# A change to a kernel

A Trainium2 kernel in raw Bass. Each change is traced through the code before it is run; then its result is given, and at the end why.

## The inputs

From the reference program:

~~~python
D_MODEL = 1024
BATCH = 1
SEQ = 1024
DEPTH = 1
DEC_BATCH = 8
DEC_SEQ = 8
PAST_LEN = 4096
PAGE_SIZE = 128
HEAD_DIM = 64
W_A = D_MODEL // 2
W_B = D_MODEL // 4
W_C = D_MODEL // 4
W_MIX = W_A + W_B + W_C
H_A = W_A // HEAD_DIM
KV_A = 2
REP_A = H_A // KV_A
Q_COLS = H_A * HEAD_DIM
KV_COLS = KV_A * HEAD_DIM
L_CMP = 32
SEL_BLOCK = 64
TOP_K = 16
N_LOCAL_FORCED = 2
FORCE_SCORE = 1.0e4
WINDOW = 512
WIN_QBLK = 128
SEL_QBLK = 64
CONV_B = 31
GN_GROUPS = 4
CONV_C = 4
LRU_BLOCKS = 4
LRU_BW = W_C // LRU_BLOCKS
LRU_C = 8.0
NUM_BUCKETS = 32
MAX_DISTANCE = 128
SM_SCALE = HEAD_DIM ** -0.5
EPS = 1e-6
NEG = -1e30
_SIZES = (Q_COLS, KV_COLS, KV_COLS, KV_COLS, KV_COLS, KV_COLS, KV_COLS, 3 * H_A, W_A, 2 * W_B, W_B, W_C, W_C)
D_IN = Q_COLS + 6 * KV_COLS + 3 * H_A + W_A + 3 * W_B + 2 * W_C
kernel_name = 'hymba_nsa_conformer_rglru_step'
~~~

The reference program's inputs, by name, type and shape:

~~~text
x_prompt: float32 [1, 1024, 1024]
x_sample: float32 [8, 8, 1024]
cache_cmp_k: float32 [1, 320, 128, 2, 64]
cache_cmp_v: float32 [1, 320, 128, 2, 64]
cache_sel_k: float32 [1, 320, 128, 2, 64]
cache_sel_v: float32 [1, 320, 128, 2, 64]
cache_win_k: float32 [1, 8, 512, 2, 64]
cache_win_v: float32 [1, 8, 512, 2, 64]
state_conv_b: float32 [1, 8, 30, 256]
state_conv_c: float32 [1, 8, 3, 256]
state_rglru: float32 [1, 8, 256]
page_table: int32 [8, 32]
rel_bias: float32 [32, 8]
g_pre: float32 [1, 1024]
g_post: float32 [1, 1024]
w_in: float32 [1, 1024, 3096]
w_out: float32 [1, 1024, 1024]
w_cmp_k: float32 [1, 32, 64]
w_cmp_v: float32 [1, 32, 64]
conv_b_w: float32 [1, 31, 256]
conv_b_b: float32 [1, 256]
gn_gain: float32 [1, 256]
gn_bias: float32 [1, 256]
w_pw_b: float32 [1, 256, 256]
conv_c_w: float32 [1, 4, 256]
conv_c_b: float32 [1, 256]
w_lru_a: float32 [1, 4, 64, 64]
b_lru_a: float32 [1, 256]
w_lru_x: float32 [1, 4, 64, 64]
b_lru_x: float32 [1, 256]
lru_lambda: float32 [1, 256]
~~~

## The kernel

This version passes the check below. Parts that the changes do not touch are left out, as marked.

~~~python
from contextlib import ExitStack
import numpy as np
import concourse.bass as bass
from concourse import mybir
F32 = mybir.dt.float32
I32 = mybir.dt.int32
ALU = mybir.AluOpType
ACT = mybir.ActivationFunctionType
X = mybir.AxisListType.X
P = 128
D = 1024
T = 1024
NB = 8
DS = 8
S = NB * DS
TOK = T + S
NT = T // P
KD = D // P
HD = 64
G = 2
R = 4
# ... lines 22 to 25 left out
WIN = 512
# ... lines 27 to 57 left out
BIAS_AT, NBIAS = columns(BIAS_COLS)
# ... lines 59 to 112 left out
    row = p % Q
# ... lines 114 to 118 left out
    row = np.arange(P)
# ... lines 120 to 127 left out
def program(nc, dram, outs, scratch):
    with ExitStack() as ctx:
        def sb(name, shape, dt=F32):
# ... lines 131 to 138 left out
        MAIN = sb("main", [P, total])
        def main(name, n=None, off=0):
# ... lines 141 to 161 left out
        ident = c_("ident")
# ... lines 163 to 191 left out
        def bank(b, n=1):
            return PS[:, 512 * b:512 * (b + n)]
# ... lines 194 to 212 left out
        st_sb, so_out, out_done = sem("st_sb"), sem("so_out"), sem("out_done")
        scan_done = sem("scan_done")
        gate_done, gates_sb = sem("gate_done"), sem("gates_sb")
        SEM = {}
# ... lines 217 to 226 left out
        first, total_mail = columns(counts)
# ... lines 228 to 252 left out
        def sp_states(sp):
            sp.dma_start(outs[15][0, :, 0:CB_W - 1 - DS, :], dram["state_conv_b"][:, DS:, :]).then_inc(out_done, 16)
            sp.wait_ge(st_sb, 1)
            sp.dma_start(outs[16][0, 0], so[0:3, 2, :]).then_inc(so_out, 16)
            for b in range(NB):
                sp.dma_start(outs[17][0, b], so[b * DS + DS - 3:(b + 1) * DS, 3, :]).then_inc(so_out, 16)
            sp.wait_ge(st_sb, 2)
            sp.dma_start(outs[18][0], so[0:1, 4, :]).then_inc(so_out, 16)
            sp.dma_start(outs[19][0], so[1:1 + NB, 4, :]).then_inc(so_out, 16)
            sp.wait_ge(st_sb, 3)
            sp.dma_start(outs[14][0, 0], so[0:CB_W - 1, 0, :]).then_inc(so_out, 16)
            sp.dma_start(outs[15][0, :, CB_W - 1 - DS:, :], so[0:S, 1, :]).then_inc(so_out, 16)
# ... lines 265 to 271 left out
        def pool_compress(pool):
            pool.wait_ge(rows_ready, 1)
            pool.wait_ge(ld_x[8], 16)
            for n in range(2 * NB):
                src = dram["cmp_k"] if n < NB else dram["cmp_v"]
                if n == NB:
                    pool.wait_ge(k_compressed, 1)
                    pool.dma_start(wcmp, dram["w_cmp_v"].to_broadcast([P, L_CMP * HD])).then_inc(ld_wcmp_v, 16)
# ... lines 280 to 284 left out
        def act_startup(act):
# ... lines 286 to 290 left out
            def loads():
# ... lines 292 to 296 left out
                act.dma_start(wcmp, dram["w_cmp_k"].to_broadcast([P, L_CMP * HD])).then_inc(ld_wcmp, 16)
# ... lines 298 to 313 left out
        def act_tables(act):
# ... lines 315 to 318 left out
            act.activation(ext_c[:, :, :, 0:CC_W - 1], b[:, 384:432].rearrange("p (c b t) -> p c b t", c=2, b=NB), ACT.Copy).then_inc(startup_evac, 1)
            act.activation(h0[:, :, :], b[:, 432:448].rearrange("p (c b) -> p c b", c=2), ACT.Copy).then_inc(startup_evac, 1)
            act.activation(strip[0:H, :], b[0:H, 0:SKEW], ACT.Copy, scale=-1.0).then_inc(startup_evac, 1)
            act.activation(cbias[:, :, 24:32], b[:, 448:512].rearrange("p (x h) -> p h x", h=H), ACT.Copy).then_inc(startup_evac, 1)
# ... lines 323 to 326 left out
            act.activation(ext_b[:, 0, :, 0:CB_W - 1], b[:, 0:240].rearrange("p (b t) -> p b t", b=NB), ACT.Copy).then_inc(startup_evac, 1)
            act.activation(ext_b[:, 1, :, 0:CB_W - 1], b[:, 240:480].rearrange("p (b t) -> p b t", b=NB), ACT.Copy).then_inc(startup_evac, 1)
            act.wait_ge(startup_evac, 6)
            act.drain().then_inc(taken[(M_TB + 1) % 2], 1)
        def act_decode_tables(act):
            posted(act, M_DB)
            act.activation(dec_bias[:, 0:NBIAS - WIN], mail_bank(M_DB)[:, 0:NBIAS - WIN], ACT.Copy).then_inc(taken[M_DB % 2], 1)
            posted(act, M_DB + 1)
            act.activation(dec_bias[:, NBIAS - WIN:], mail_bank(M_DB + 1), ACT.Copy).then_inc(taken[(M_DB + 1) % 2], 1)
        def act_project(act, n, s0=0, s1=2):
            n0, n1 = CHUNKS[0][1], CHUNKS[1][1]
            for s in range(s0, s1):
                o = proj[:, 2 * PORDER[n] + s, :]
                act.wait_ge(proj_ps[s], n + 1)
                act.activation(o[:, 0:n0], bank(3 * s)[:, 0:n0], ACT.Copy)
                act.activation(o[:, n0:].rearrange("p (c n) -> p c n", c=2),
                               bank(3 * s + 1, 2).rearrange("p (c n) -> p c n", c=2)[:, :, 0:n1], ACT.Copy)
                act.drain().then_inc(proj_sb[s], 1)
# ... lines 345 to 405 left out
        def act_last_states(act):
            posted(act, M_H)
            act.activation(so[0:1 + NB, 4, :], mail_bank(M_H)[0:1 + NB, 0:256], ACT.Copy).then_inc(taken[M_H % 2], 1)
            act.wait_ge(taken[M_H % 2], M_H // 2 + 1)
            act.drain().then_inc(st_sb, 1)
        def act_branch_gates(act):
            for j, (t0, n) in enumerate(CHUNKS):
                posted(act, M_G + j)
                act.activation(gates_t[:, t0:t0 + n], mail_bank(M_G + j)[:, 0:n], ACT.Copy).then_inc(taken[(M_G + j) % 2], 1)
# ... lines 415 to 449 left out
        def dve_startup(dve):
            dve.wait_ge(ld_par, 16)
            def square(n):
                rows = P if n < NT else S
                dve.wait_ge(sq_done, n + 1)
                dve.tensor_scalar(rstd[0:rows, n:n + 1], ssq[0:rows, n:n + 1], 1.0 / D, EPS, ALU.mult, ALU.add).then_inc(mean_sq, 1)
# ... lines 456 to 461 left out
            def evac(n):
                w = P if n < NT else S
                for h in range(2):
                    m = 2 * n + h
                    dve.wait_ge(x_turned, m + 1)
                    src = bank(6 + m % 2).rearrange("p (k t) -> p k t", k=4)[:, :, 0:w]
                    g = p_("g_pre", 4 * h, 4).rearrange("p (k o) -> p k o", o=1).to_broadcast([P, 4, w])
                    dve.tensor_tensor(xT[:, 4 * h:4 * h + 4, n * P:n * P + w], src, g, ALU.mult).then_inc(xt_done, 1)
# ... lines 470 to 476 left out
        def dve_compress(dve, a0, a1):
            w = wcmp.rearrange("p (j d) -> p j d", j=L_CMP)
            for a in range(a0, a1):
# ... lines 480 to 491 left out
                dve.tensor_tensor(half[:, h, :], stage[:, h, 0:P], stage[:, h, P:2 * P], ALU.add).then_inc(stage_free[h], 1)
# ... lines 493 to 533 left out
        def dve_softplus(dve):
            dve.wait_ge(a_done, 1)
            dve.tensor_scalar(spl[:, 4:6], spl[:, 2:4], 1.0, None, ALU.add).then_inc(th_done, 1)
# ... lines 537 to 570 left out
        def dve_scan(dve):
            for c in range(2):
# ... lines 573 to 581 left out
                dve.tensor_tensor_scan(th, a, iu, 0.0, ALU.mult, ALU.add).then_inc(h_done, 1)
# ... lines 583 to 596 left out
        def dve_var(dve, k0, k1):
            for k, (c, t0, n) in list(enumerate(CC))[k0:k1]:
# ... lines 599 to 601 left out
                dve.tensor_scalar(v, mail_bank(m)[:, 0:n], EPS, None, ALU.add).then_inc(taken[m % 2], 1)
# ... lines 603 to 619 left out
        def pe_tables(pe):
# ... lines 621 to 634 left out
            for c in range(2):
                for a in range(2):
                    last = pe.transpose(b[:, 240 * c + 120 * a:240 * c + 120 * (a + 1)],
                                        states[0:120, 256 * a + c * P:256 * a + (c + 1) * P], ident[0:120, 0:120])
            post(pe, M_TB + 1, last)
        def pe_decode_table(pe, h):
            m, first, n = ((M_DB, 0, NBIAS - WIN), (M_DB + 1, NBIAS - WIN, WIN))[h]
            bank_free(pe, m)
            b = mail_bank(m)[:, 0:n]
            pe.matmul(b, oh[0:DS, OH_TOK:OH_TOK + P], oh[0:DS, OH_MASK + first:OH_MASK + first + n], start=True, stop=False)
            for v in range(2):
                a = OH_BIAS + v * NBIAS + first
                last = pe.matmul(b, tok_tab[:, v, :], oh[:, a:a + n], start=False, stop=(v == 1))
            post(pe, m, last)
        def pe_startup(pe):
            pe.wait_ge(ld_cst, 16)
            def turn(n):
                pe.wait_ge(x_scaled, n + 1)
                rows = P if n < NT else S
                for h in range(2):
# ... lines 655 to 657 left out
                    for k in range(4):
                        kk = 4 * h + k
                        last = pe.transpose(bank(6 + m % 2)[:, k * P:k * P + rows], xn[0:rows, n, kk * P:(kk + 1) * P], ident[0:rows, 0:rows])
# ... lines 661 to 695 left out
        def pe_states_c(pe):
# ... lines 697 to 700 left out
            for c in range(2):
                x = proj[:, XC + c, :]
                pe.transpose(b[0:3, c * P:(c + 1) * P], x[:, T - 3:T], ident)
                last = pe.transpose(b[0:S, 256 + c * P:256 + (c + 1) * P], x[:, T:], ident)
            post(pe, M_STC, last)
        def pe_states_b(pe):
# ... lines 707 to 709 left out
            for c in range(2):
                pe.transpose(b[0:CB_W - 1, c * P:(c + 1) * P], uu[c][:, T - CB_W + 1:T], ident)
                last = pe.transpose(b[0:S, 256 + c * P:256 + (c + 1) * P], uu[c][:, T:], ident)
            post(pe, M_STB, last)
        def pe_gates(pe, k0, k1):
            if k0 == 0:
                pe.wait_ge(ld_wbc, 16)
                pe.wait_ge(uc_done, 1)
            for k, (c, t0, n) in list(enumerate(CC + CC))[k0:k1]:
# ... lines 719 to 721 left out
        def pe_mean(pe, k0, k1):
            pe.wait_ge(conv_done, 2)
            for k, (c, t0, n) in list(enumerate(CC))[k0:k1]:
# ... lines 725 to 727 left out
        def pe_var(pe, k0, k1):
            for k, (c, t0, n) in list(enumerate(CC))[k0:k1]:
# ... lines 730 to 741 left out
        def pe_last_states(pe):
# ... lines 743 to 745 left out
            for c in range(2):
                last = pe.transpose(mail_bank(m)[0:1 + NB, c * P:(c + 1) * P], i_gate[c][:, T - 1::DS], ident)
            post(pe, m, last)
        def pe_branch_gates(pe):
            pe.wait_ge(ld_wc, 16)
            pe.wait_ge(pads_done, 2)
            for j, (t0, n) in enumerate(CHUNKS):
# ... lines 753 to 759 left out
        def pe_turn_gates(pe):
            bank_free(pe, M_GT)
            pe.wait_ge(gates_sb, 3)
            for n in range(NT + 1):
                w = P if n < NT else S
# ... lines 765 to 771 left out
        oraw = carve(X0 + 2 * 9 * P, 2 * 4 * 512).rearrange("p (b c n) -> p b c n", b=2, c=4)
        a1 = X0 + 6 * 9 * P
        ptc = carve(a1, NT * G * P).rearrange("p (i g q) -> p i g q", i=NT, g=G)
        prob = carve(a1 + 2048, 4 * 512).rearrange("p (b g n) -> p b g n", b=2, g=G)
        probt = carve(a1 + 4096, 4 * 512).rearrange("p (b g n) -> p b g n", b=2, g=G)
        vb = carve(a1 + 6144, R * P).rearrange("p (r c) -> p r c", r=R)
        oo = carve(a1 + 6656, 2 * R * P).rearrange("p (b n) -> p b n", b=2)
# ... lines 779 to 822 left out
        names = """bc_done nat_ps nat_sb nat_out kc_ready vb_ready cmp_max cmp_exp cmp_p cmp_pt_ps cmp_pt kct_sb
            qbd_ready dc_sub dc_exp dc_pair dc_p ld_sel topk_done vnt_ready za_silu
            s_ps s_max p_sb t_ps t_sb pv_ps side_ps side_sb o_sb2 stat_gap stat_exp w_ready mixing oz
# ... lines 826 to 836 left out
        def pe_natural(pe):
            wait_projections(pe)
            for n in range(9):
                w = P if n < NT else S
# ... lines 841 to 843 left out
                for s, c in enumerate(NAT):
                    last = pe.transpose(b[0:w, s * P:(s + 1) * P], proj[:, c, n * P:n * P + w], ident)
                last.then_inc(SEM["nat_ps"], 1)
        def act_natural(act):
            for n in range(9):
                w = P if n < NT else S
                act.wait_ge(SEM["nat_ps"], n + 1)
                o, i = nat[0:w, :, n, :], bank(2 * (n % 2), 2)[0:w, 0:6 * P].rearrange("p (s c) -> p s c", s=6)
                act.activation(o, i, ACT.Copy).then_inc(SEM["nat_sb"], 1)
        def wait_natural(eng):
            eng.wait_ge(SEM["nat_sb"], 9)
        def sp_natural(sp):
            for k, key in enumerate(("win_k", "win_v")):
                sp.dma_start(outs[11 + 2 * k][0, :, 0:WIN - DS].rearrange("b w g d -> b w (g d)"), dram[key][:, DS:, :]).then_inc(out_done, 16)
            wait_natural(sp)
            for s, o in ((2, 2), (3, 4), (4, 6), (0, 8)):
                sp.dma_start(outs[o][0, 0].rearrange("(n p) g d -> p n (g d)", p=P), nat[:, s, 0:NT, :]).then_inc(SEM["nat_out"], 16)
                sp.dma_start(outs[o + 1][0].rearrange("b t g d -> (b t) (g d)"), nat[0:S, s, 8, :]).then_inc(SEM["nat_out"], 16)
            for s, o in ((5, 10), (1, 12)):
                sp.dma_start(outs[o][0, 0].rearrange("(n p) g d -> p n (g d)", p=P), nat[:, s, NT - WIN // P:NT, :]).then_inc(SEM["nat_out"], 16)
                sp.dma_start(outs[o + 1][0, :, WIN - DS:].rearrange("b t g d -> b t (g d)"), nat[0:S, s, 8, :]).then_inc(SEM["nat_out"], 16)
        def dve_prompt_blocks(dve):
            wait_projections(dve, 8)
            q = proj[:, QT:QT + R, :]
            dve.tensor_scalar(q[:, :, 0:T], q[:, :, 0:T], -HD ** -0.5, None, ALU.mult)
            dve.tensor_scalar(q[:, :, T:], q[:, :, T:], HD ** -0.5, None, ALU.mult)
            dve.memset(kcb, 0.0)
            for k, (c, w) in enumerate(((KC, "wk"), (VC, "wv"))):
# ... lines 872 to 876 left out
                dve.tensor_reduce(kcs[:, k, :], prod, X, ALU.add)
            dve.drain()
            for g in range(G):
                dve.tensor_scalar(kcb[g * HD:(g + 1) * HD, g * 32:(g + 1) * 32], kcs[g * HD:(g + 1) * HD, 0, :], -1.0, None, ALU.mult)
            dve.tensor_copy(vc4.rearrange("p (r n) -> p r n", r=R), kcs[:, 1:2, :].to_broadcast([P, R, 32]))
            dve.drain().then_inc(SEM["kc_ready"], 1)
        def pe_prompt_blocks(pe):
            pe.wait_ge(SEM["kc_ready"], 1)
            bank_free(pe, M_VC)
            post(pe, M_VC, pe.transpose(mail_bank(M_VC)[:, 0:P], vc4, ident))
        def pe_prompt_scores(pe, m):
            bank_free(pe, m)
            s = mail_bank(m).rearrange("p (i r n) -> p i r n", i=2, r=R)
            for j in range(2):
                i = 2 * (m - M_PC) + j
                for r in range(R):
                    last = pe.matmul(s[:, j, r, :], proj[:, QT + r, i * P:(i + 1) * P], kcb, start=True, stop=True)
            post(pe, m, last)
        def act_prompt_values(act):
            posted(act, M_VC)
            act.activation(vct, mail_bank(M_VC)[:, 0:P], ACT.Copy).then_inc(taken[M_VC % 2], 1)
        def dve_prompt_scores(dve, m):
            o = sc.rearrange("p (i g r n) -> p i g r n", i=NT, r=R, g=G)
            posted(dve, m)
            for j in range(2):
                i = 2 * (m - M_PC) + j
                s = mail_bank(m)[:, j * 256:(j + 1) * 256].rearrange("p (r g n) -> p g r n", r=R, g=G)
                b = cbias[:, :, 28 - 4 * i:60 - 4 * i].rearrange("p (g r) n -> p g r n", g=G)
                last = dve.tensor_tensor(o[:, i], s, b, ALU.add)
# ... lines 906 to 916 left out
        def dve_prompt_norm(dve):
# ... lines 918 to 920 left out
            dve.tensor_reduce(lc, rows, X, ALU.add)
# ... lines 922 to 933 left out
        def pe_prompt_turn(pe):
            pe.wait_ge(SEM["cmp_p"], 1)
            wait_natural(pe)
            for k in range(2 * NT):
                last = pe.transpose(bank(0, 4)[:, k * P:(k + 1) * P], sc[:, k * P:(k + 1) * P], ident)
            last.then_inc(SEM["cmp_pt_ps"], 1)
        def act_prompt_turn(act):
            act.wait_ge(SEM["cmp_pt_ps"], 1)
            flat = ptc.rearrange("p i g q -> p (i g q)")
            for h in range(2):
                act.activation(flat[:, h * T:(h + 1) * T], bank(2 * h, 2), ACT.Copy)
# ... lines 945 to 950 left out
        def pe_decode_keys(pe):
            pe.wait_ge(k_compressed, 1)
            for m in range(M_KT, M_KT + 2):
                bank_free(pe, m)
                for b in range(4):
                    last = pe.transpose(mail_bank(m)[:, b * P:(b + 1) * P], kcn[:, 4 * (m - M_KT) + b, :], ident)
                post(pe, m, last)
        def act_decode_keys(act):
            act.wait_ge(SEM["kc_ready"], 1)
            for m in range(M_KT, M_KT + 2):
                posted(act, m)
                act.activation(kct[:, (m - M_KT) * 512:(m - M_KT + 1) * 512], mail_bank(m), ACT.Copy).then_inc(taken[m % 2], 1)
            act.wait_ge(taken[m % 2], m // 2 + 1)
            act.drain().then_inc(SEM["kct_sb"], 1)
        def dve_decode_queries(dve):
# ... lines 966 to 968 left out
            for g in range(G):
                rows = slice(g * HD, (g + 1) * HD)
                for r in range(R):
                    dve.tensor_copy(qbd[rows].rearrange("p b (g t r) -> p b g t r", g=G, r=R)[:, :, g, :, r],
                                    proj[rows, QT + r, T:].rearrange("p (b t) -> p b t", b=NB))
            dve.drain().then_inc(SEM["qbd_ready"], 1)
        def dve_new_values(dve):
            wait_projections(dve, 10)
            for k, c in enumerate((VS, VW)):
# ... lines 978 to 997 left out
        def dve_decode_scores(dve):
# ... lines 999 to 1002 left out
            dve.tensor_reduce(gd[:, :, :].rearrange("p a b -> p (a b)"), gtmp[:, :, :], X, ALU.add)
# ... lines 1004 to 1006 left out
            dve.tensor_tensor(scd, mail_bank(M_DC).rearrange("p (a n) -> p a n", a=4), bias, ALU.add).then_inc(taken[M_DC % 2], 1)
# ... lines 1008 to 1011 left out
        def dve_decode_norm(dve):
            spread = lambda x: x.rearrange("p (a o) -> p a o", o=1).to_broadcast([P, 4, P])
            dve.wait_ge(SEM["dc_exp"], 1)
            dve.tensor_reduce(sm[:, 4:8], scd, X, ALU.add)
# ... lines 1016 to 1021 left out
            dve.tensor_tensor(pair4, two[:, :, :, 0], two[:, :, :, 1], ALU.add).then_inc(SEM["dc_pair"], 1)
            dve.drain()
            dve.tensor_tensor(scd, scd, spread(gd[:, :, 0]), ALU.mult).then_inc(SEM["dc_p"], 1)
        def act_decode_exp(act):
            act.wait_ge(SEM["dc_sub"], 1)
            act.activation(scd, scd, ACT.Exp).then_inc(SEM["dc_exp"], 1)
        def pe_importance(pe):
# ... lines 1029 to 1035 left out
            for pr in range(4):
                last = pe.transpose(mail_bank(M_DPT)[:, pr * P:(pr + 1) * P], scd[:, pr, :], ident)
# ... lines 1038 to 1050 left out
        def act_decode_turn(act):
            act.wait_ge(SEM["cmp_max"], 1)
            posted(act, M_DPT)
            act.activation(ptd, mail_bank(M_DPT), ACT.Copy).then_inc(taken[M_DPT % 2], 1)
        def pe_masks(pe):
# ... lines 1056 to 1061 left out
            for h in range(2):
                m = M_VN + h
                bank_free(pe, m)
                for b in range(4):
                    last = pe.transpose(mail_bank(m)[0:2 * DS, b * P:(b + 1) * P], vnt[:, (4 * h + b) * 2 * DS:(4 * h + b + 1) * 2 * DS], ident)
                post(pe, m, last)
        def act_masks(act):
            posted(act, M_MASK)
            act.activation(halves, mail_bank(M_MASK)[:, 0:4 * NBLK], ACT.Copy).then_inc(taken[M_MASK % 2], 1)
            for h in range(2):
                posted(act, M_VN + h)
                act.activation(vn[0:2 * DS, h * 512:(h + 1) * 512], mail_bank(M_VN + h)[0:2 * DS, :], ACT.Copy).then_inc(taken[(M_VN + h) % 2], 1)
        BIG = 3e38
        STEPS, TILE_STEPS, TILE_PARTS, PARTS = [], {}, {}, []
        ORDER = list(range(NT - 1, -1, -1))
        for i in ORDER:
            first_step = len(STEPS)
            if i < 4:
# ... lines 1080 to 1114 stand in the diff
            dve.memset(vb, 0.0)
            dve.wait_ge(taken[M_VC % 2], M_VC // 2 + 1)
            dve.drain()
            for r in range(R):
                dve.tensor_copy(vb[32 * r:32 * r + 32, r, :], vct[32 * r:32 * r + 32, :])
            dve.drain().then_inc(SEM["vb_ready"], 1)
        def act_pairs(act):
            def evac(k):
                for g in range(G):
                    n = width(k)
# ... lines 1125 to 1131 stand in the diff
                    act.wait_ge(SEM["s_max"], 2 * k + g + 1)
                    for h in range(heads):
                        u = c * 8 + (r0 + h) * 2 + g
                        last = act.activation(prob[:, k % 2, g, h * nk_ * P:(h + 1) * nk_ * P], score_set(k, g)[:, h * nk_ * P:(h + 1) * nk_ * P],
                                              ACT.Exp, scale=-1.0, bias=peaks_p[:, i % 2, u:u + 1], accum_out=sums[:, i % 2, u:u + 1])
                    last.then_inc(SEM["p_sb"], 1)
# ... lines 1138 to 1150 stand in the diff
                i, c, br, k0, nk_, kind, r0, heads = STEPS[k]
                n = width(k)
                dve.wait_ge(SEM["s_ps"], k + 1)
                for g in range(G):
                    s = score_set(k, g)[:, 0:n]
                    u0 = c * 8 + r0 * 2 + g
                    m = peaks_p[:, i % 2, u0:u0 + 2 * heads - 1:2]
                    h = 1 + g * R + r0
                    if heads == 1 and kind == "near":
                        if n == 512:
                            v = s.rearrange("p (a n) -> p a n", a=2)
                            dve.tensor_tensor_reduce(v, v, diag[:, 0:h + 1:h, :], 1.0, BIG, ALU.add, ALU.min, m).then_inc(SEM["s_max"], 1)
                        else:
                            dve.tensor_tensor(s[:, n - 2 * P:], s[:, n - 2 * P:], diag[:, h, :], ALU.add)
                            dve.drain()
                            dve.tensor_reduce(m, s, X, ALU.min).then_inc(SEM["s_max"], 1)
                    else:
                        v = s.rearrange("p (h n) -> p h n", h=heads)
                        if kind == "near":
                            dve.tensor_tensor(v, v, diag[:, h:h + heads, 2 * P - nk_ * P:], ALU.add)
                            dve.drain()
                        if kind == "edge":
                            dve.tensor_tensor(v, v, c_("winmask").rearrange("p (o n) -> p o n", o=1).to_broadcast([P, heads, P]), ALU.add)
# ... lines 1174 to 1186 stand in the diff
                w = wgt.rearrange("p (b f u) -> p b f u", b=2, u=8)
                return pk, gp, w, lsum.rearrange("p (b u) -> p b u", b=2)
            def gaps(i):
                pk, gp, w, top = views(i)
                dve.tensor_tensor(top, pk[:, :, 0, :], pk[:, :, 1, :], ALU.min)
                dve.drain()
                for f in range(2):
                    last = dve.tensor_tensor(gp[:, :, f, :], top, pk[:, :, f, :], ALU.subtract)
                last.then_inc(SEM["stat_gap"], 1)
            def weights(i):
                pk, gp, w, top = views(i)
                l = sums[:, i % 2, 0:8 * TILE_PARTS[i]]
                gate = gate_n[:, i, H:3 * H].rearrange("p (b g r) -> p b r g", b=2, g=G)
                by_head = lsum.rearrange("p (b r g) -> p b r g", b=2, g=G)
                dve.wait_ge(SEM["p_sb"], 2 * TILE_STEPS[i][1])
                if i >= 4:
# ... lines 1203 to 1205 left out
                    dve.tensor_tensor(top, w[:, :, 0, :], w[:, :, 1, :], ALU.add)
# ... lines 1207 to 1217 left out
                last.then_inc(SEM["w_ready"], 1)
            def side(m):
                at_, i, kind, c = SIDE[m]
                dve.wait_ge(SEM["side_ps"], m + 1)
                if kind == "cmp":
                    if i < NT - 2:
                        dve.wait_ge(SEM["oz"], ORDER.index(i) - 1)
                    dve.tensor_copy(oo[:, i % 2, :], bank(7)).then_inc(SEM["side_sb"], 1)
                else:
                    o = oraw[:, i % 2, c, :]
# ... lines 1228 to 1248 stand in the diff
            added = 0
            for m, (at_, i, kind, c) in enumerate(SIDE):
                if kind == "weight":
                    pool.wait_ge(SEM["side_sb"], m + 1)
                    if added:
# ... lines 1254 to 1260 stand in the diff
        def pe_pairs(pe):
            pe.wait_ge(SEM["cmp_pt"], 1)
# ... lines 1263 to 1272 stand in the diff
                        last = pe.matmul(score_set(k, g)[:, h * nk_ * P:(h + 1) * nk_ * P], proj[rows, QT + r0 + h, i * P:(i + 1) * P],
                                         proj[rows, (KS, KW)[br], k0 * P:(k0 + nk_) * P], start=True, stop=True)
                last.then_inc(SEM["s_ps"], 1)
# ... lines 1276 to 1302 stand in the diff
                            last = pe.matmul(bank(7)[g * HD:(g + 1) * HD, r * P:(r + 1) * P], vb[:, r, g * HD:(g + 1) * HD], ptc[:, i, g, :], start=True, stop=True)
                else:
                    pe.wait_ge(SEM["w_ready"], ORDER.index(i) + 1)
                    for r in range(R):
                        for g in range(G):
# ... lines 1308 to 1325 stand in the diff
                pool.indirect_dma_start(kd[:, b2, :], None, dram["sel_k"],
                                        bass.IndirectOffsetOnAxis(row16[:, 2 * pr + b2:2 * pr + b2 + 1], 0)).then_inc(kd_ld[b2], 16)
        def pool_values(pool, pr):
            for b2 in range(2):
                pool.indirect_dma_start(vd[:, b2, :], None, dram["sel_v"],
                                        bass.IndirectOffsetOnAxis(row16[:, 2 * pr + b2:2 * pr + b2 + 1], 0)).then_inc(vd_ld[b2], 16)
        def pool_first_keys(pool):
            pool.wait_ge(taken[M_MASK % 2], M_MASK // 2 + 1)
            pool.wait_ge(SEM["cmp_pt_ps"], 1)
            pool.wait_ge(so_out, 16 * N_SO)
            pool.wait_ge(k_compressed, 2)
            pool_keys(pool, 0)
        def pool_decode(pool):
            pool.wait_ge(SEM["oz"], NT)
# ... lines 1340 to 1346 left out
        def sp_decode(sp):
            for pr in range(4):
                for src, dst, ld, used in ((dram["win_k"], kw_d, kw_ld, "wkused"), (dram["win_v"], vw_d, vw_ld, "wvused")):
                    if pr == 0:
                        sp.wait_ge(SEM["oz"], NT)
# ... lines 1352 to 1356 left out
        def turned(eng, c, pr):
# ... lines 1358 to 1363 left out
            (eng.activation(o, i, ACT.Copy) if par == 0 else eng.tensor_copy(o, i)).then_inc(dp_sb[par], 1)
        def act_decode(act):
            act.wait_ge(SEM["dpair"], 1)
            with act.Fori(0, 4) as pr:
                act.wait_ge(SEM["wkused"], pr + 1)
                act.activation(qcur, kcn_flat[:, bass.ds(pr * 2 * Q, 2 * Q)], ACT.Copy)
                new = proj[:, KS:KW + 1:2, bass.ds(pr * 2 * DS + T, 2 * DS)]
                act.activation(kncur, new.rearrange("p k (b t) -> p b k t", b=2), ACT.Copy)
                act.drain().then_inc(SEM["cur_ready"], 1)
                for c in range(NC + 1):
# ... lines 1374 to 1376 left out
                    act.activation(ktc[:, c % 2].rearrange("p b n -> p (b n)"), bank(2 + 2 * (c % 2), 2), ACT.Copy).then_inc(SEM["kt_sb"], 1)
                act.wait_ge(SEM["wvused"], pr + 1)
                act.activation(pcur, ptd[:, bass.ds(pr * P, P)], ACT.Copy)
                act.activation(vccur, vcn_flat[:, bass.ds(pr * 2 * P, 2 * P)], ACT.Copy)
                act.activation(vncur[0:2 * DS, :], vn[0:2 * DS, bass.ds(pr * 2 * P, 2 * P)], ACT.Copy).then_inc(SEM["cur_values"], 1)
# ... lines 1382 to 1390 left out
        def dve_decode(dve):
# ... lines 1392 to 1397 left out
            with dve.Fori(0, 4) as pr:
# ... lines 1399 to 1401 left out
                for c in range(NC + 1):
                    dve.wait_ge(SEM["sd_ps"], pr * (NC + 1) + (c + 1))
                    s = bank(c % 2)
                    if c < NC:
                        v = s.rearrange("p (j k) -> p j k", j=4)
                        e = v[:, :, P - NEAR:]
                        dve.tensor_tensor(e, e, near[:, 4 * c:4 * c + 4, :], ALU.add)
                        dve.drain()
                        m = mask2.rearrange("p (o k) -> p o k", o=1).to_broadcast([P, 4, P])
                        dve.tensor_tensor_reduce(sd[:, c * 512:(c + 1) * 512].rearrange("p (j k) -> p j k", j=4), v, m, 1.0, NEG,
                                                 ALU.add, ALU.max, peaks[:, c:c + 1]).then_inc(SEM["sd_used"], 1)
                    else:
                        two = sd[:, NEW:NEW + 4 * DS].rearrange("p (k t) -> p k t", t=DS)[:, 0:4:3, :]
                        dve.tensor_tensor(two, bank(7)[:, 0:2 * DS].rearrange("p (k t) -> p k t", k=2),
                                          new.rearrange("p (o t) -> p o t", o=1).to_broadcast([P, 2, DS]), ALU.add)
                        dve.tensor_tensor_reduce(sd[:, NEW_W + DS:], s, win, 1.0, NEG, ALU.add, ALU.max, peaks[:, NC + 2:NC + 3])
# ... lines 1418 to 1425 left out
                dve.tensor_reduce(sm[:, 42:43], sm[:, 28:28 + PIECES], X, ALU.add)
# ... lines 1427 to 1434 left out
                dve.scalar_tensor_tensor(osb, bank(6)[:, 0:P], sm[:, 44:45], osb, ALU.mult, ALU.add)
                dve.drain()
                dve.tensor_tensor(osb, osb, bank(6)[:, P:2 * P], ALU.add).then_inc(SEM["o_sb"], 1)
                dve.wait_ge(SEM["ot_ps"], pr + 1)
                for g in range(G):
                    rows = slice(g * HD, (g + 1) * HD)
                    o = bank(6)[rows, 2 * P:3 * P].rearrange("p (b g t r) -> p g r b t", b=2, g=G, r=R)[:, g]
                    z = proj[rows, ZA:ZA + R, bass.ds(pr * 2 * DS + T, 2 * DS)].rearrange("p r (b t) -> p r b t", b=2)
                    dve.tensor_tensor(z, o, z, ALU.mult)
                dve.drain().then_inc(SEM["dpair"], 1)
        def pe_decode(pe):
            pe.wait_ge(SEM["oz"], NT)
            pe.drain().then_inc(SEM["wkused"], 1)
            pe.drain().then_inc(SEM["wvused"], 1)
            with pe.Fori(0, 4) as pr:
                def turn(c):
# ... lines 1451 to 1455 left out
                    for b2 in range(2):
                        src = kd[:, b2, c * 512:(c + 1) * 512] if c < NC else kw_d[:, b2, :]
                        for j in range(4):
                            last = pe.transpose(bank(2 + 2 * (c % 2) + b2)[:, j * P:(j + 1) * P], src[:, j * P:(j + 1) * P], ident)
                    last.then_inc(SEM["kt_ps"], 1)
                def scores(c):
                    if 2 <= c:
                        pe.wait_ge(SEM["sd_used"], pr * NC + (c - 1))
                    pe.wait_ge(SEM["kt_sb"], pr * (NC + 1) + (c + 1))
                    for b2 in range(2):
                        last = pe.matmul(bank(c % 2)[Q * b2:Q * (b2 + 1), :], qcur[:, Q * b2:Q * (b2 + 1)], ktc[:, c % 2, b2, :], start=True, stop=True)
                    last.then_inc(SEM["sd_ps"], 1)
# ... lines 1468 to 1470 left out
                for c in range(NC + 1):
# ... lines 1472 to 1474 left out
                    scores(c)
# ... lines 1476 to 1480 left out
                def turn_p(c):
                    if c >= 2:
                        pe.wait_ge(dp_sb[c % 2], pr * ((NC + 2) // 2) + c // 2)
                    if c <= NC:
# ... lines 1485 to 1487 left out
                        for j in range(4):
                            last = pe.transpose(bank(4 + c % 2)[:, j * P:(j + 1) * P], sd[:, a + j * P:a + (j + 1) * P], ident)
                    else:
                        for k in range(2):
                            last = pe.transpose(bank(4 + c % 2)[0:2 * DS, k * P:(k + 1) * P], sd[:, NEW + 2 * DS * k:NEW + 2 * DS * (k + 1)], ident)
# ... lines 1493 to 1495 left out
                def values(c):
                    pe.wait_ge(dp_sb[c % 2], pr * ((NC + 2) // 2) + (c // 2 + 1))
                    if c in (0, NC):
                        for b2 in range(2):
                            pe.wait_ge((vd_ld if c == 0 else vw_ld)[b2], pr * 16 + 16)
                    if c <= NC:
                        for j in range(4):
                            for b2 in range(2):
                                o = selected(b2) if c < NC else window(b2)
                                v = (vd[:, b2, c * 512:(c + 1) * 512] if c < NC else vw_d[:, b2, :])[:, j * P:(j + 1) * P]
                                last = pe.matmul(o, ptd2[:, c % 2, j * P + Q * b2:j * P + Q * (b2 + 1)], v, start=(c in (0, NC) and j == 0), stop=False)
                    else:
                        for k, o in enumerate((selected, window)):
                            for b2 in range(2):
                                last = pe.matmul(o(b2), ptd2[0:2 * DS, c % 2, k * P + Q * b2:k * P + Q * (b2 + 1)],
                                                 vncur[0:2 * DS, b2 * P:(b2 + 1) * P], start=False, stop=True)
                    last.then_inc(dv[c % 2], 1)
# ... lines 1513 to 1517 left out
                for c in range(NC + 2):
                    if c <= NC:
                        turn_p(c + 1)
                    values(c)
# ... lines 1522 to 1526 left out
                pe.transpose(bank(6)[:, 2 * P:3 * P], osb, ident).then_inc(SEM["ot_ps"], 1)
# ... lines 1528 to 1533 left out
        def rows_of(n):
            return P if n < NT else S
        def x_rows(n):
            return dram["x_prompt"][n * P:(n + 1) * P, :] if n < NT else dram["x_sample"]
        def y_rows(n):
            return outs[0][0, n * P:(n + 1) * P, :] if n < NT else outs[1].rearrange("b t d -> (b t) d")
        def sp_output(sp):
            sp.wait_ge(SEM["oz"], NT)
# ... lines 1542 to 1579 left out
        def dve_output(dve):
            dve.wait_ge(SEM["ld_gp"], 16)
            for n in range(9):
                w, b = rows_of(n), n % 3
                dve.wait_ge(SEM["y_sq"], n + 1)
                dve.tensor_scalar(rstd[0:w, n:n + 1], ssq[0:w, n:n + 1], 1.0 / D, EPS, ALU.mult, ALU.add).then_inc(SEM["y_ms"], 1)
# ... lines 1586 to 1592 left out
                dve.tensor_tensor(xo[0:w, b, :], xo[0:w, b, :], y, ALU.add).then_inc(SEM["y_out"], 1)
        yb = carve(X0 + 4 * D, 2 * D).rearrange("p (b n) -> p b n", b=2)
        N_SO = 5 + NB
        N_NAT = 12
        @block.sync
        def _(sp):
# ... lines 1599 to 1612 left out
            sp.wait_ge(so_out, 16 * N_SO)
# ... lines 1614 to 1622 left out
        def _(act):
# ... lines 1624 to 1626 left out
            act_project(act, 0)
            act_tables(act)
            act_decode_tables(act)
            act_project(act, 1, 0, 1)
            act_states(act, M_STC, 2, 3)
            act_project(act, 1, 1, 2)
            act_gates(act, 0, 6)
            act_project(act, 2, 0, 1)
            act_gates(act, 6, 12)
            act_project(act, 2, 1, 2)
# ... lines 1637 to 1639 left out
            act_project(act, 3)
# ... lines 1641 to 1645 left out
            act_project(act, 4)
            act_bc_inputs(act, 2)
            act_project(act, 5)
            act_project(act, 6, 0, 1)
            act_squares(act, 0, 4)
            act_project(act, 6, 1, 2)
            act_squares(act, 4, 6)
            act_project(act, 7, 0, 1)
            act_var(act)
            act_project(act, 7, 1, 2)
            act.wait_ge(scan_done, 1)
            act_project(act, 8, 0, 1)
            act_swish(act)
            act_project(act, 8, 1, 2)
            act_project(act, 9)
            act.wait_ge(SEM["bc_done"], 1)
            act_decode_keys(act)
# ... lines 1663 to 1672 stand in the diff
            act_masks(act)
            act_natural(act)
            act_prompt_turn(act)
            act_pairs(act)
            act_decode(act)
            act_output(act)
        @block.vector
        def _(dve):
            dve_tables(dve)
            dve_rows(dve)
# ... lines 1683 to 1792 left out
def lay_out(i):
    w_in, w_out = i["w_in"][0], i["w_out"][0]
    kv = 6 * G * HD
    q0, kv0 = 0, H * HD
    gate0 = kv0 + kv
    za0 = gate0 + 3 * H
    glu0 = za0 + H * HD
# ... lines 1800 to 1802 left out
    def pair(a, r):
        return np.r_[a + r * HD:a + (r + 1) * HD, a + (r + R) * HD:a + (r + R + 1) * HD]
    def run(a, n):
        return [np.arange(a + P * c, a + P * (c + 1)) for c in range(n)]
    tiles = run(glu0, 4) + run(xc0, 2) + run(zb0, 2) + run(zc0, 2) + [pair(q0, r) for r in range(R)] \
        + run(kv0, 6) + [pair(za0, r) for r in range(R)]
# ... lines 1809 to 1811 left out
    rows = np.concatenate([pair(0, r) for r in range(R)] + [np.arange(512, 1024)])
# ... lines 1813 to 1815 left out
    def blocks(w):
        o = np.zeros((P, 2, P), np.float32)
        for c in range(2):
            for h in range(2):
                o[h * HD:(h + 1) * HD, c, h * HD:(h + 1) * HD] = w[2 * c + h]
# ... lines 1821 to 1827 left out
    pool = lambda a, n: a[0].reshape(-1, n * G * HD)
    return {
# ... lines 1830 to 1847 left out
        "win_k": i["cache_win_k"][0].reshape(NB, WIN, G * HD), "win_v": i["cache_win_v"][0].reshape(NB, WIN, G * HD),
    }
_KV_P, _KV_S = (1, 1, T, G, HD), (1, NB, DS, G, HD)
_WIN_P, _WIN_S = (1, 1, WIN, G, HD), (1, NB, WIN, G, HD)
_OUTS = [(1, T, D), (NB, DS, D)] + [_KV_P, _KV_S] * 4 + [_WIN_P, _WIN_S] * 2 \
    + [(1, 1, CB_W - 1, 256), (1, NB, CB_W - 1, 256), (1, 1, CC_W - 1, 256), (1, NB, CC_W - 1, 256), (1, 1, 256), (1, NB, 256)]
def kernel(**inputs):
# ... lines 1855 to 1858 left out
    for name, a in lay_out({k: np.asarray(v) for k, v in inputs.items()}).items():
        a = np.ascontiguousarray(a)
        arrays[f"in_{name}_dram"] = a
        dram[name] = nc.dram_tensor(f"in_{name}_dram", a.shape, mybir.dt.from_np(a.dtype), kind="ExternalInput").ap()
    outs = [nc.dram_tensor(f"out_{n}_dram", shape, F32, kind="ExternalOutput").ap() for n, shape in enumerate(_OUTS)]
    strip = nc.dram_tensor("bias_strip", (H, P, SKEW), F32, kind="Internal").ap()
# ... lines 1865 to 1868 left out
~~~

## The check

Each version is built for the chip and then run in the instruction-level simulator with its race detector on. The run must end, and the outputs must be finite and agree with the reference within bounds. A version can fail by a data race, a semaphore race, a deadlock, NaN or inf, wrong values, a read of memory that it has not written, or a refusal by the build. The simulator fills memory that was never written with NaN and refuses most reads of bytes that still belong to an earlier tile.

## Change 1, to the kernel above

~~~diff
--- before.py
+++ after.py
@@ -1080,35 +1080,60 @@
                 parts = [(0, 0, i + 1, "near"), (1, 0, i + 1, "near")]
             else:
                 parts = [(0, 0, i - 3, "far"), (0, i - 3, 4, "near"), (1, i - 4, 1, "edge"), (1, i - 3, 4, "near")]
-            for c, (br, k0, nk_, kind) in enumerate(parts):
+            order = [0, 1, 3, 2] if i in (5, 7) else [2, 0, 1, 3] if i == 6 else [2, 1, 3, 0] if i == 4 else [0, 1]
+            for c in order:
+                br, k0, nk_, kind = parts[c]
+                first = len(STEPS)
                 heads = 1 if nk_ == 3 else 4 // nk_
                 for r0 in range(0, R, heads):
                     STEPS.append((i, c, br, k0, nk_, kind, r0, heads))
-                PARTS.append((i, c, len(STEPS)))
+                PARTS.append((i, c, first, len(STEPS)))
             TILE_STEPS[i] = (first_step, len(STEPS))
             TILE_PARTS[i] = len(parts)
         NS = len(STEPS)
-        PART_NO = {(i, c): n for n, (i, c, end) in enumerate(PARTS)}
+        FIRST_PART = {i: next(n for n, p in enumerate(PARTS) if p[0] == i) for i in ORDER}
+        LAST_PART = {i: max(n for n, p in enumerate(PARTS) if p[0] == i) for i in ORDER}
         def width(k):
             return STEPS[k][4] * STEPS[k][7] * P
+        BATCH, n = [], 0
+        SECOND = set()
+        while n < len(PARTS):
+            i, c, a, b = PARTS[n]
+            if b - a == 1 and n + 1 < len(PARTS) and PARTS[n + 1][3] - PARTS[n + 1][2] == 1:
+                BATCH.append([a, a + 1])
+                SECOND.add(n + 1)
+                n += 2
+            else:
+                BATCH += [list(range(k, min(k + 2, b))) for k in range(a, b, 2)]
+                n += 1
+        B_OF = {k: b for b, ks in enumerate(BATCH) for k in ks}
+        PART_OF = {k: n for n, p in enumerate(PARTS) for k in range(p[2], p[3])}
+        def batch(b):
+            return BATCH[b] if 0 <= b < len(BATCH) else []
+        ROUND = [("s", k) for k in BATCH[0]]
+        for b in range(len(BATCH)):
+            ROUND += [("t", k) for k in BATCH[b]] + [("s", k) for k in batch(b + 1)]
+        PLACE = {x: n for n, x in enumerate(ROUND)}
         def score_set(k, g):
-            return bank(2 * (k % 2) + g)
-        def gap_at(i):
-            return TILE_STEPS[i][1] if i >= 4 else None
-        def weight_at(i):
-            return TILE_STEPS[i][1] + (2 if i >= 4 else 0)
-        SIDE = []
+            return bank(2 * (PLACE["s", k] % 3) + g)
+        def turn_set(k, g):
+            return bank(2 * (PLACE["t", k] % 3) + g)
+        def values_bank(n):
+            return bank(7 if n in SECOND else 6)
+        def done_batch(i):
+            return B_OF[TILE_STEPS[i][1] - 1]
+        SLOTS = [(b, j) for b in range(1, len(BATCH) + 1) for j in range(len(BATCH[b - 1]))
+                 if not any(PART_OF[k] in SECOND for k in BATCH[b - 1])]
+        TAIL = len(BATCH) + 1
+        SLOTS += [(TAIL, j) for j in range(2 * R)]
+        SIDE, at_slot = [], 0
         for i in ORDER:
-            SIDE.append((weight_at(i), i, "cmp", 0))
-            for c in range(TILE_PARTS[i]):
-                SIDE.append((weight_at(i) + 1 + c, i, "weight", c))
-        SIDE = sorted(SIDE, key=lambda x: (x[0], -x[1]))
-        SPREAD_NO, n = {}, 0
-        for at_, i, kind, c in SIDE:
-            if kind == "weight":
-                SPREAD_NO[i, c] = n
-                n += 1
-        LAST = SIDE[-1][0]
+            for c in [None] + [PARTS[n][1] for n in range(FIRST_PART[i], LAST_PART[i] + 1)]:
+                while SLOTS[at_slot][0] < done_batch(i) + (c is not None):
+                    at_slot += 1
+                SIDE.append((SLOTS[at_slot], i, "cmp" if c is None else "weight", c))
+                at_slot += 1
+        LAST_SIDE = {i: max(m for m, x in enumerate(SIDE) if x[1] == i) for i in ORDER}
         def dve_pairs_prepare(dve):
             wait_projections(dve)
             dve.memset(diag[:, 0, :], 0.0)
@@ -1125,7 +1150,7 @@
                     act.wait_ge(SEM["t_ps"], 2 * k + g + 1)
                     if k >= 2:
                         act.wait_ge(SEM["pv_ps"], k - 1)
-                    act.activation(probt[:, k % 2, g, 0:n], bank(4 + g)[:, 0:n], ACT.Copy).then_inc(SEM["t_sb"], 1)
+                    act.activation(probt[:, k % 2, g, 0:n], turn_set(k, g)[:, 0:n], ACT.Copy).then_inc(SEM["t_sb"], 1)
             def exp(k):
                 i, c, br, k0, nk_, kind, r0, heads = STEPS[k]
                 for g in range(G):
@@ -1138,13 +1163,13 @@
             def join(i):
                 act.wait_ge(SEM["stat_gap"], 8 - i)
                 act.activation(gap, gap, ACT.Exp).then_inc(SEM["stat_exp"], 1)
-            exp(0)
-            for k in range(NS):
-                evac(k)
-                if k + 1 < NS:
-                    exp(k + 1)
-                for i in range(4, NT):
-                    if TILE_STEPS[i][1] + 1 == k:
+            for b, ks in enumerate(BATCH):
+                for k in ks:
+                    exp(k)
+                for k in ks:
+                    evac(k)
+                for i in range(NT - 1, 3, -1):
+                    if done_batch(i) == b:
                         join(i)
         def dve_pairs(dve):
             def peak(k):
@@ -1174,13 +1199,13 @@
                             dve.drain()
                         dve.tensor_reduce(m, v, X, ALU.min).then_inc(SEM["s_max"], 1)
             def part_out(n):
-                i, c, end = PARTS[n]
+                i, c, first, end = PARTS[n]
                 dve.wait_ge(SEM["pv_ps"], end)
                 if n == 0:
                     dve.wait_ge(SEM["nat_out"], 16 * N_NAT)
-                if c == 0 and i < NT - 2:
+                if n == FIRST_PART[i] and i < NT - 2:
                     dve.wait_ge(SEM["oz"], ORDER.index(i) - 1)
-                dve.tensor_copy(oraw[:, i % 2, c, :], bank(6)).then_inc(SEM["o_sb2"], 1)
+                dve.tensor_copy(oraw[:, i % 2, c, :], values_bank(n)).then_inc(SEM["o_sb2"], 1)
             def views(i):
                 pk = peaks_p[:, i % 2, :].rearrange("p (b f u) -> p b f u", b=2, u=8)
                 gp = gap.rearrange("p (b f u) -> p b f u", b=2, u=8)
@@ -1228,21 +1253,24 @@
                     dve.tensor_tensor(o, o, bank(7), ALU.mult).then_inc(SEM["side_sb"], 1)
             dve.wait_ge(strip_in, 16)
             wait_natural(dve)
-            peak(0)
-            peak(1)
-            for k in range(LAST + 1):
-                for n, (i, c, end) in enumerate(PARTS):
-                    if end == k:
-                        part_out(n)
+            for k in BATCH[0]:
+                peak(k)
+            for b in range(TAIL + 1):
+                for j, k in enumerate(batch(b - 1)):
+                    if k + 1 == PARTS[PART_OF[k]][3]:
+                        part_out(PART_OF[k])
+                    for m, item in enumerate(SIDE):
+                        if item[0] == (b, j):
+                            side(m)
                 for m, item in enumerate(SIDE):
-                    if item[0] == k:
+                    if item[0][0] == b == TAIL:
                         side(m)
-                if k + 2 < NS:
-                    peak(k + 2)
+                for k in batch(b + 1):
+                    peak(k)
                 for i in ORDER:
-                    if gap_at(i) == k:
+                    if i >= 4 and done_batch(i) - 1 == b:
                         gaps(i)
-                    if weight_at(i) == k:
+                    if done_batch(i) == b:
                         weights(i)
         def pool_pairs(pool):
             pool.wait_ge(SEM["za_silu"], 2)
@@ -1254,7 +1282,7 @@
                         pool.wait_ge(SEM["mixing"], added)
                     pool.tensor_tensor(oo[:, i % 2, :], oo[:, i % 2, :], oraw[:, i % 2, c, :], ALU.add).then_inc(SEM["mixing"], 1)
                     added += 1
-                    if c == TILE_PARTS[i] - 1:
+                    if m == LAST_SIDE[i]:
                         pool.wait_ge(SEM["mixing"], added)
                         z = proj[:, ZA:ZA + R, i * P:(i + 1) * P]
                         pool.tensor_tensor(z, oo[:, i % 2, :].rearrange("p (r q) -> p r q", r=R), z, ALU.mult).then_inc(SEM["oz"], 1)
@@ -1263,10 +1291,14 @@
             for h in range(2):
                 pe.wait_ge(taken[(M_VN + h) % 2], (M_VN + h) // 2 + 1)
             pe.wait_ge(SEM["vb_ready"], 1)
+            def place_free(kind, k):
+                n = PLACE[kind, k] - 3
+                if n >= 0:
+                    before, m = ROUND[n]
+                    pe.wait_ge(SEM["p_sb"] if before == "s" else SEM["t_sb"], 2 * m + 2)
             def scores(k):
                 i, c, br, k0, nk_, kind, r0, heads = STEPS[k]
-                if k >= 2:
-                    pe.wait_ge(SEM["p_sb"], 2 * (k - 2) + 2)
+                place_free("s", k)
                 for h in range(heads):
                     for g in range(G):
                         rows = slice(g * HD, (g + 1) * HD)
@@ -1276,27 +1308,35 @@
             def turn(k):
                 for g in range(G):
                     pe.wait_ge(SEM["p_sb"], 2 * k + g + 1)
-                    if k >= 1:
-                        pe.wait_ge(SEM["t_sb"], 2 * (k - 1) + g + 1)
+                    if g == 0:
+                        place_free("t", k)
                     for e in range(width(k) // P):
-                        last = pe.transpose(bank(4 + g)[:, e * P:(e + 1) * P], prob[:, k % 2, g, e * P:(e + 1) * P], ident)
+                        last = pe.transpose(turn_set(k, g)[:, e * P:(e + 1) * P], prob[:, k % 2, g, e * P:(e + 1) * P], ident)
                     last.then_inc(SEM["t_ps"], 1)
             def values(k):
                 i, c, br, k0, nk_, kind, r0, heads = STEPS[k]
-                if r0 == 0 and PART_NO[i, c] > 0:
-                    pe.wait_ge(SEM["o_sb2"], PART_NO[i, c])
+                n = PART_OF[k]
+                if k == PARTS[n][2]:
+                    if n in SECOND:
+                        pe.wait_ge(SEM["side_sb"], sum(x[0][0] <= B_OF[k] for x in SIDE))
+                    else:
+                        free = max((m for m in range(n) if m not in SECOND), default=-1)
+                        pe.wait_ge(SEM["o_sb2"], free + 1) if free >= 0 else None
                 for g in range(G):
                     pe.wait_ge(SEM["t_sb"], 2 * k + g + 1)
                 for e in range(nk_):
                     for g in range(G):
                         p = probt[:, k % 2, g, 0:width(k)].rearrange("p (h e q) -> p h e q", h=heads, e=nk_)[:, :, e, :]
-                        o = bank(6)[g * HD:(g + 1) * HD, r0 * P:(r0 + heads) * P].rearrange("p (h q) -> p h q", h=heads)
+                        o = values_bank(n)[g * HD:(g + 1) * HD, r0 * P:(r0 + heads) * P].rearrange("p (h q) -> p h q", h=heads)
                         last = pe.matmul(o, nat[:, br, k0 + e, g * HD:(g + 1) * HD], p, start=(e == 0), stop=(e == nk_ - 1))
                 last.then_inc(SEM["pv_ps"], 1)
             def side(m):
                 at_, i, kind, c = SIDE[m]
                 if m > 0:
                     pe.wait_ge(SEM["side_sb"], m)
+                behind = [n for n in SECOND if B_OF[PARTS[n][2]] + 1 < at_[0]]
+                if behind:
+                    pe.wait_ge(SEM["o_sb2"], max(behind) + 1)
                 if kind == "cmp":
                     for r in range(R):
                         for g in range(G):
@@ -1308,18 +1348,21 @@
                             u = c * 8 + 2 * r + g
                             last = pe.matmul(bank(7)[g * HD:(g + 1) * HD, r * P:(r + 1) * P], wgt[:, u:u + 1].to_broadcast([P, HD]), ident, start=True, stop=True)
                 last.then_inc(SEM["side_ps"], 1)
-            scores(0)
-            scores(1)
-            for k in range(LAST + 1):
-                if 1 <= k <= NS:
-                    values(k - 1)
+            for k in BATCH[0]:
+                scores(k)
+            for b in range(TAIL + 1):
+                for j, k in enumerate(batch(b - 1)):
+                    values(k)
+                    for m, item in enumerate(SIDE):
+                        if item[0] == (b, j):
+                            side(m)
                 for m, item in enumerate(SIDE):
-                    if item[0] == k:
+                    if item[0][0] == b == TAIL:
                         side(m)
-                if k < NS:
+                for k in batch(b):
                     turn(k)
-                if k + 2 < NS:
-                    scores(k + 2)
+                for k in batch(b + 1):
+                    scores(k)
         NC = PAST // 512
         def pool_keys(pool, pr):
             for b2 in range(2):
@@ -1663,10 +1706,10 @@
             act_prompt_values(act)
             act_project(act, 10)
             act_prompt_exp(act)
+            act_decode_exp(act)
+            act.wait_ge(so_out, 16 * N_SO)
+            act_project(act, 11, 0, 1)
             act_branch_a_gates(act, 0, 2)
-            act.wait_ge(so_out, 16 * N_SO)
-            act_decode_exp(act)
-            act_project(act, 11, 0, 1)
             act_decode_turn(act)
             act_project(act, 11, 1, 2)
             act_branch_a_gates(act, 2, 4)
~~~

### Trace

1. The hunks, in order.
- Parts get a per-tile `order`. `PARTS` gains `first`. New names include `BATCH`, `SECOND`, `ROUND`, `PLACE`, `SLOTS` and `TAIL`. Score and turn sets rotate over bank pairs 0-1, 2-3, 4-5. `values_bank` is 6 or 7. `gap_at` and `weight_at` are removed.
- `evac` reads `turn_set`.
- The ACT loop runs by batch: exps, evacs, then `join`.
- `part_out` uses `FIRST_PART` and `values_bank`.
- The DVE loop runs by batch, with `gaps` at `done_batch(i) - 1` and `weights` at `done_batch(i)`.
- Pool raises `oz` at `LAST_SIDE`.
- PE gets `place_free` (`p_sb`, `t_sb`), new waits in `values` and `side` (`side_sb`, `o_sb2`), and a batch loop.
- ACT main: `act_decode_exp`, the `so_out` wait and `act_project(act, 11, 0, 1)` move ahead of `act_branch_a_gates(act, 0, 2)`.

2. Steps and parts.
- Tile 7: c0 0-3, c1 4-7, c3 8-11, c2 12 (parts 0-3).
- Tile 6: c2 13, c0 14-17, c1 18-21, c3 22-25 (parts 4-7).
- Tile 5: c0 26-27, c1 28-31, c3 32-35, c2 36 (parts 8-11).
- Tile 4: c2 37, c1 38-41, c3 42-45, c0 46 (parts 12-15).
- Tile 3: 47-54. Tile 2: 55-62. Tile 1: 63-66. Tile 0: 67, 68. NS = 69.
- Batches: b0 [0,1], b6 [12,13], b12 [24,25], b18 [36,37], b23 [46], b24 [47,48], b34 [67,68].
- `SECOND` = {4, 12, 23}, 35 batches, `TAIL` = 36.
- `done_batch` for tiles 7 to 0: 6, 12, 18, 23, 27, 31, 33, 34.

3. Can the bank rotation overwrite a live pair? `ROUND` = s0 s1 t0 t1 s2 s3 t2 t3, on pairs 0, 1, 2, 0, 1, 2, 0, 1.
- t1 reuses s0's pair and waits `p_sb >= 2`.
- s2 waits `p_sb >= 4` (s1). s3 waits `t_sb >= 2` (t0). t2 waits `t_sb >= 4` (t1).
- Around b23 the list runs s46 t46 s47 s48 t47; t47 follows t46 and waits `t_sb >= 94`.
ACT increments both semaphores in step order, two per step, so `2 * m + 2` names exactly step m. ACT's order exp0, exp1, evac0, evac1 meets each wait without a cycle.

4. `prob` and `probt` by `k % 2`. `exp(k)` waits `s_max`, which follows `s_ps >= k + 1`. PE issues `scores` of batch b+1 after the turns of batch b. The Trainium skill, TensorE: Matmul & The Clock Gate, states that matmuls complete in program order, so turn(k-2) has finished reading `prob`. `evac(k)` keeps `pv_ps >= k - 1`, and values(k-2) comes before turn(k) on PE. Both buffers are covered.

5. `SIDE` slots. b = 7, 19 and 35 are excluded.
- Tile 7: cmp (6,0), weights (8,0) (8,1) (9,0) (9,1).
- Tile 6: cmp (12,0), weights at 13, 13, 14, 14.
- Tile 5: cmp 18, weights 20, 20, 21, 21.
- Tile 4: cmp 23, weights 24, 25, 25, 26.
- Tile 3: 27, 28, 28. Tile 2: 31, 32, 32. Tile 1: 33, 34, 34.
- Tile 0: (36,0), (36,1), (36,2), inside the 8 tail slots.

6. Bank 7 is now shared by values and sides. values(13) of part 4 waits `side_sb >= 1`, the count of slots with b ≤ 6, which is the copy of cmp (6,0). The side at (8,0) finds 6 + 1 < 8 and waits `o_sb2 >= 5`, which is `part_out(4)`. For part 23 the tail side waits `o_sb2 >= 24`. On bank 6, part 5 waits `o_sb2 >= 4` (part 3). Each handover has its wait.

7. `oraw`, `oo` and `wgt` reuse.
- `part_out(8)` at b = 14 waits `oz >= 1`, tile 7, whose last side is at b = 9.
- `part_out(12)` at b = 19 waits `oz >= 2`, tile 6, finished at b = 14.
- `part_out(22)` at b = 35 waits `oz >= 6`, tile 2, finished at b = 32.
- `weights(0)` at the end of b = 34 follows the DVE sides (34,0) and (34,1), which waited `side_ps`.
- `weights(7)` at b = 6 waits `p_sb >= 26`. `join(7)` follows evac 13, which needs turn(13) in PE's b = 6.
None of these waits points forward in its own chain.

8. Does `gaps(i)` see finished peaks? Its first instruction is `dve.tensor_tensor(top, pk[:, :, 0, :], pk[:, :, 1, :], ALU.min)`. Neither `views` nor `gaps` has a wait or a drain before it. `pk` covers all 32 columns of `peaks_p[:, i % 2]`.
In the old loop `gaps` ran at k = end, after `part_out` had waited `pv_ps >= end`. That count follows values, evac, turn and exp of the tile's last step, and exp waited `s_max`. The peak writes were therefore complete. Now `gaps(i)` runs in trip `done_batch(i) - 1`, directly after `for k in batch(b + 1): peak(k)`, which holds the tile's last step.

9. Each tile in turn.
- Tile 7, b = 5: peak(12), peak(13), gaps(7). Step 13 is "edge" and its branch has `dve.drain()`, which falls after peak(12)'s writes. Step 13's own writes go to parity 0. Closed by that drain.
- Tile 6, b = 11: peak(24), peak(25), gaps(6). Both steps are c = 3, "near", heads 1, n = 512. Each is a lone `tensor_tensor_reduce(..., m).then_inc(SEM["s_max"], 1)` with no drain. Step 25 has r0 = 3, so u0 = 24 + 6 + g, columns 30 and 31 of parity 0. Step 24 writes 28 and 29. `pk[:, :, 1, :]` covers columns 8-15 and 24-31. The very next DVE instruction reads column 31, and DVE never waits on `s_max`.
- Tile 5, b = 17: step 37 is "edge" and its drain covers peak(36).
- Tile 4, b = 22: peak(46) is "far", a bare `tensor_reduce(m, v, X, ALU.min)` into columns 0 to 7. `gaps(4)` reads them at once.
The Trainium skill, VectorE: DVE Perf Modes, warns that the pipeline flush after each DVE op does not make a same-engine read-after-write safe and that stale reads were measured without a semaphore. Tiles 6 and 4 thus have an unordered write and read of `peaks_p`.

10. The ACT main reorder. `act_decode_exp` keeps its `dc_sub` wait and `act_project(act, 11, 0, 1)` still follows the `so_out` wait. The body of `act_branch_a_gates` and the placement of `scd` are left out, so this hunk is not decided here.

11. Weighing. The bank rotation, the bank 7 handovers and the `oz` counts close, and no cycle appears in the printed waits. The one fault found is the read in `gaps(6)` of peaks written by the instruction just before it, with no drain or wait. It is fixed in DVE's program order and so stands on every schedule. It is met first at b = 11 and again at b = 22. The forecast is a data race on `peaks_p`. A pass would need the detector to treat back-to-back DVE instructions as ordered.

Verdict before the run: it fails with a data race (chance of passing: 14 in 100).

### Result

The version failed with a data race.

~~~text
RaceCondition: Single-core race (core 0)
READ(main) without proper synchronization with prior op WRITE(main) which is DVE instruction #645, but this READ is only synchronized with DVE instructions through #643.
Prior Instruction I-2902 : DVE TENSOR_TENSOR_REDUCE_ADD_MIN wait:S[s_ps]>=25 out=[dt.float32@PS_set:[[4096, 128], [1, 512]], dt.float32@main_set+22812:[[43008, 128], [2, 1]]] in=[dt.float32@PS_set:[[4096, 128], [1, 512]], dt.float32@diag_set:[[2304, 128], [768, 2], [1, 256]], 300000000000000000000000000000000000000, 1] isa_opcode=175 verify=True op_name=TENSOR_TENSOR_REDUCE_ADD_MIN rd1_en=True subdim=0 shape=CustomDveShape.STT imm2=0.0 row=1 perf_max=0 stateful=False 
Current Instruction I-2907 : DVE TensorTensor out=[dt.float32@main_set+22944:[[43008, 128], [1, 16]]] in=[dt.float32@main_set+22784:[[43008, 128], [16, 2], [1, 8]], dt.float32@main_set+22792:[[43008, 128], [16, 2], [1, 8]]] op=AluOpType.min 
Current Instruction Traceback:
  File
~~~

## Trying a fix

Step 9 found this at tile 6. `s_ps`>=25 is step 24; its g = 0 peak at 22812 is column 28, which I-2907 reads undrained. Likewise, `part_out(17)`, `part_out(19)` and `part_out(21)` directly precede the `side` multiply of the same `oraw` slice. Both reads need a drain. The traceback is cut.

~~~diff
--- before.py
+++ after.py
@@ -1214,4 +1214,5 @@
             def gaps(i):
                 pk, gp, w, top = views(i)
+                dve.drain()
                 dve.tensor_tensor(top, pk[:, :, 0, :], pk[:, :, 1, :], ALU.min)
                 dve.drain()
@@ -1251,4 +1252,5 @@
                 else:
                     o = oraw[:, i % 2, c, :]
+                    dve.drain()
                     dve.tensor_tensor(o, o, bank(7), ALU.mult).then_inc(SEM["side_sb"], 1)
             dve.wait_ge(strip_in, 16)
~~~

The first drain completes every peak write before `gaps` reads it, for tiles 6 and 4 alike. The second completes `part_out` before the multiply at (28,1), (32,1) and (34,1), where PE's waits do not cover that copy. Neither drain changes a semaphore count or adds a cross-engine wait. The remaining risk lies in left-out lines of `weights` and in the moved ACT calls, whose operands are not all printed. Chance of passing: 80 in 100.

The patched version passed the check.

The pass confirms that the patched version is ordered for the check (it was not run on a chip). The `gaps` drain cures the reported race. The `side` drain was not tested alone, so the runs do not show the `oraw` race, but in the printed code no drain or wait covers those three copies before the multiply. "Both reads need a drain" is too strong: a semaphore wait would serve. Drains also fall where none is needed, at tiles 7 and 5 and most weight sides.

## Why change 1 failed

Program order on DVE does not make a read after a write safe without a drain or a wait: the Trainium skill, VectorE: DVE Perf Modes. Before the change, `part_out`'s wait `pv_ps >= end` stood ahead of `gaps` and covered the peaks through `exp`.

A chip would likely be harmed too. That page says one intervening op removed the stale read it measured, but step 25's last peak is written directly before the read.

The trace in hindsight. Steps 8 and 9 decided it, and they hold. Step 9 stressed column 31; the detector stopped at an earlier peak, which that step also listed. The tile 4 pair is real by the code (not run alone), and the patched version drains it. Step 7 checked `oraw` only against Pool's `oz` and missed `part_out` followed at once by `side` at (28,1), (32,1) and (34,1). Step 10 rested on left-out lines; the patched version keeps that reorder, which clears it for the check. The doubt in step 11 is settled: the detector does not take DVE program order alone as ordering a read after a write.

To carry over. When a schedule change moves a DVE reader next to the DVE instruction that writes its input, find which wait ordered the pair before, even one placed for another purpose. Then check, for every loop trip and branch, that a drain, or a semaphore wait that covers the write, still stands between them. The wait on `side_ps` in `side` stands between `part_out` and the multiply but does not cover the copy.
